# A change to a kernel

A Trainium2 kernel in Tile. Each change is traced through the code before it is run; then its result is given, and at the end why.

## The inputs

From the reference program:

~~~python
D_MODEL = 2048
BATCH = 1
SEQ = 256
DEPTH = 1
MIX_WIDTH = D_MODEL
GDN_HEADS = 8
GDN_HEAD_DIM = 128
GDN_WIDTH = GDN_HEADS * GDN_HEAD_DIM
GDN_CONV = 4
GDN_CHUNK = 64
MOBA_HEADS = 8
MOBA_HEAD_DIM = (MIX_WIDTH - GDN_WIDTH) // MOBA_HEADS
MOBA_WIDTH = MOBA_HEADS * MOBA_HEAD_DIM
MOBA_BLOCK = 256
MOBA_TOPK = 3
MOBA_Q_CHUNK = 32
ROPE_DIM = MOBA_HEAD_DIM // 4
ROPE_THETA = 500000.0
D_FF = 256 * ((8 * D_MODEL // 3 + 255) // 256)
N_MOD = 9
NORM_EPS = 1e-6
IN_COLS = 4 * GDN_WIDTH + 2 * GDN_HEADS + 3 * MOBA_WIDTH
kernel_name = "hymba_gdn_moba_macaron_adaln_block"
_drawn_inputs = setup_inputs
def setup_inputs(seed: int = 0) -> dict:
    key = jax.random.key(seed)
    ks = jax.random.split(key, 24)
    f32 = jnp.float32
    def dense(k, fan_in, shape, gain=1.0):
        return jax.random.normal(k, shape, f32) * (gain * fan_in ** -0.5)
    def gain_vec(k, n):
        return 1.0 + 0.1 * jax.random.normal(k, (DEPTH, n), f32)
    x = jax.random.normal(ks[0], (BATCH, SEQ, D_MODEL), f32)
    c = jax.random.normal(ks[1], (BATCH, D_MODEL), f32)
    w_ada = dense(ks[2], D_MODEL, (DEPTH, D_MODEL, N_MOD * D_MODEL), 0.5)
    b_ada = 0.02 * jax.random.normal(ks[3], (DEPTH, N_MOD * D_MODEL), f32)
    ffn1_pre_g = gain_vec(ks[4], D_MODEL)
    ffn1_post_g = gain_vec(ks[5], D_MODEL)
    ffn1_w_gate = dense(ks[6], D_MODEL, (DEPTH, D_MODEL, D_FF))
    ffn1_w_up = dense(ks[7], D_MODEL, (DEPTH, D_MODEL, D_FF))
    ffn1_w_down = dense(ks[8], D_FF, (DEPTH, D_FF, D_MODEL))
    mix_pre_g = gain_vec(ks[9], D_MODEL)
    mix_post_g = gain_vec(ks[10], D_MODEL)
    w_in = dense(ks[11], D_MODEL, (DEPTH, D_MODEL, IN_COLS))
    gdn_conv_w = dense(ks[12], GDN_CONV, (DEPTH, GDN_CONV, 3 * GDN_WIDTH))
    gdn_a_log = jnp.log(jax.random.uniform(ks[13], (DEPTH, GDN_HEADS), f32, 1.0, 16.0))
    dt = jnp.exp(jax.random.uniform(ks[14], (DEPTH, GDN_HEADS), f32, math.log(1e-3), math.log(1e-1)))
    gdn_dt_bias = dt + jnp.log(-jnp.expm1(-dt))
    gdn_norm_g = gain_vec(ks[15], GDN_HEAD_DIM)
    w_out = dense(ks[16], MIX_WIDTH, (DEPTH, MIX_WIDTH, D_MODEL))
    ffn2_pre_g = gain_vec(ks[17], D_MODEL)
    ffn2_post_g = gain_vec(ks[18], D_MODEL)
    ffn2_w_gate = dense(ks[19], D_MODEL, (DEPTH, D_MODEL, D_FF))
    ffn2_w_up = dense(ks[20], D_MODEL, (DEPTH, D_MODEL, D_FF))
    ffn2_w_down = dense(ks[21], D_FF, (DEPTH, D_FF, D_MODEL))
    return {"x": x, "c": c, "w_ada": w_ada, "b_ada": b_ada,
            "ffn1_pre_g": ffn1_pre_g, "ffn1_post_g": ffn1_post_g,
            "ffn1_w_gate": ffn1_w_gate, "ffn1_w_up": ffn1_w_up, "ffn1_w_down": ffn1_w_down,
            "mix_pre_g": mix_pre_g, "mix_post_g": mix_post_g, "w_in": w_in,
            "gdn_conv_w": gdn_conv_w, "gdn_a_log": gdn_a_log, "gdn_dt_bias": gdn_dt_bias,
            "gdn_norm_g": gdn_norm_g, "w_out": w_out,
            "ffn2_pre_g": ffn2_pre_g, "ffn2_post_g": ffn2_post_g,
            "ffn2_w_gate": ffn2_w_gate, "ffn2_w_up": ffn2_w_up, "ffn2_w_down": ffn2_w_down}
def setup_inputs(seed=0):
    import zlib
    import numpy as np
    out = dict(_drawn_inputs(seed))
    spreads = {}
    factors = {'ffn1_post_g': 3.39, 'ffn2_pre_g': 2.877, 'ffn2_post_g': 3.993}
    for name, (base, spread) in spreads.items():
        noise = np.random.default_rng([zlib.crc32(name.encode()), seed]).standard_normal(out[name].shape)
        drawn = base * np.exp(spread * noise) if base else spread * noise
        out[name] = jnp.asarray(drawn.astype(out[name].dtype))
    for name, factor in factors.items():
        out[name] = (out[name] * factor).astype(out[name].dtype)
    return out
~~~

## The kernel

This version passes the check below. Parts that the changes do not touch are left out, as marked.

~~~python
from contextlib import ExitStack, nullcontext
import numpy as np
import concourse.bass as bass
import concourse.bacc as bacc
import concourse.tile as tile
from concourse import bass_utils, mybir
F32 = mybir.dt.float32
F32R = mybir.dt.float32r
I32 = mybir.dt.int32
BF16 = mybir.dt.bfloat16
AF = mybir.ActivationFunctionType
ALU = mybir.AluOpType
AX = mybir.AxisListType
PSUM = bass.MemoryType.PSUM
P = 128
SEQ = 256
NT = SEQ // P
D = 2048
KC = D // P
NF = 5632 // 512
PARTS = (range(0, 4), range(4, 8), range(8, NF))
W2 = 2 * P
EPS = 1e-6
SCALE = 128.0 ** -0.5
NEG = -1e30
MAGIC1 = float(0x5F3759DF)
MAGIC = float(0x5F3759DF - (3 << 23) - (1 << 31))
LEAD = 14
STEPS = ((0, 2), (2, 5), (5, 8), (8, 12), (12, 16))
DRAIN, EARLY = 2, 1
FILL1, FILL2, FILL3 = 0.56, 0.76, 0.2
RB, WB = 4, 4
NB4, NB2 = 7, 12
WARM, WARM0 = (10, 18), 5
APART = 6
OFF = 16
LAG_G, LAG_ROWS, LAG_SUMS, LAG_TURN = 6, 2, 4, 1
BANKS6 = ["acc"] * 4 + ["mix"] * 2
LEVELS = (2, 4, 8, 16, 32, 64)
C_Z, C_AB, C_MQ, C_MK, C_MV = 3072, 4096, 4112, 5136, 6160
def constants():
    i = np.arange(P)
    f = np.float32
    c = {}
    c["ident"] = np.eye(P)
    c["ones"] = np.ones((P, P))
    c["tri"] = (i[:, None] <= i[None, :])
    c["emask"] = np.where(i[:, None] <= i[None, :], 0.0, NEG)
    c["m1"] = ((i[None, :] % 2 == 1) & (i[:, None] == i[None, :] - 1))
    for s in LEVELS:
        c[f"m{s}"] = ((i[:, None] // s) % 2 == 1) & (i[None, :] // s == i[:, None] // s - 1)
    sm = np.where(i[None, :] <= i[:, None], 0.0, NEG)
    c["smask"] = np.concatenate([sm, np.zeros((P, P)), sm], axis=1)
    inv = 500000.0 ** (-np.arange(0, 32, 2, dtype=np.float32) / np.float32(32))
    ang = np.arange(SEQ, dtype=np.float32)[:, None] * inv.astype(np.float32)[None, :]
    for n, v in (("cos", np.cos(ang)), ("sin", np.sin(ang))):
        c[n] = v.reshape(NT, P, 16).transpose(1, 0, 2).reshape(P, NT * 16)
    off, cols = {}, ([], [])
    for k, v in c.items():
        m = k[0] == "m" or k in ("emask", "smask")
        off[k] = (m, sum(w.shape[1] for w in cols[m]), v.shape[1])
        cols[m].append(v.astype(f))
    full, masks = (np.ascontiguousarray(np.concatenate(w, axis=1)) for w in cols)
    return full, masks.astype(mybir.dt.np(BF16)), off
CONST, MASKS, COFF = constants()
NC = CONST.shape[1]
class Layer:
    def __init__(self, nc, tc, dr):
        self.nc, self.tc, self.dr = nc, tc, dr
        self.jobs, self.credit = [], 0.0
        self.queues = ([], [], [])
        self.done = {}
    def step(self):
        for q in self.queues:
            while q:
                if next(q[0], True):
                    q.pop(0)
                    continue
                break
    def steps_left(self):
        while any(self.queues):
            self.step()
    def split(self, src, hi, lo):
        self.nc.scalar.copy(hi, src)
        return self.nc.vector.tensor_tensor(lo, src, hi.bitcast(F32), op=ALU.subtract)
    def wtile(self, src, extra=()):
        rows, cols = src.shape
        n, h = rows // P, 1024 // cols
        out = []
        for k in range(0, n, h):
            m = min(h, n - k)
            t = self.rawp.tile([P, h, cols], F32, name="raw", tag="raw")[:, :m]
            self.nc.sync.dma_start(t, src[k * P:(k + m) * P].rearrange("(c p) n -> p c n", p=P))
            hi, lo = extra.pop(0)() if extra else (self.wp.tile([P, h, cols], F32R, name="w" + n, tag="w" + n)
                                                   for n in ("hi", "lo"))
            hi, lo = hi[:, :m], lo[:, :m]
            self.low = self.split(t, hi, lo)
            out.append((hi, lo))
            self.fill()
        return lambda c: (out[c // h][0][:, c % h], out[c // h][1][:, c % h])
    def prod(self, out, a, b, first, last):
        mm = self.nc.tensor.matmul
        mm(out, a[0], b[0], start=first, stop=False)
        mm(out, a[0], b[1], start=False, stop=False)
        return mm(out, a[1], b[0], start=False, stop=last)
    def unit(self, acc, rows, src, col, stat, last=1, extra=()):
        rows = list(rows)
        groups = [[r] for r in rows[:-last]] + [rows[-last:]]
        for g in groups:
            ws = [self.wtile(src[r * 512:(r + 1) * 512, col:col + 512], extra) for r in g]
            for t in range(NT):
                s = slice(t * P, (t + 1) * P)
                for r, w in zip(g, ws):
                    for c in range(4):
                        hi, lo = stat(r * 4 + c)
                        self.mm = self.prod(acc[t], (hi[:, s], lo[:, s]), w(c), r == rows[0] and c == 0,
                                            r == rows[-1] and c == 3)
                self.step()
    def bank(self, kind, shape):
        b = self.banks[kind]
        b.append(b.pop(0))
        return self.psum.tile(shape, F32, name=kind, tag=b[-1], bufs=4 if b[-1] == "acc" else 2)
    def new_acc(self, tag=None):
        if tag:
            self.banks["acc"] = [tag] * 2
        return [self.bank("acc", [P, 512]) for _ in range(NT)]
    def h_at(self, k):
        return self.hT[k // 4][0][:, k % 4], self.hT[k // 4][1][:, k % 4]
    def fill(self):
        if self.jobs:
            self.credit += self.rate
            while self.credit >= 1 and self.jobs:
                self.credit -= 1
                self.jobs.pop(0)()
    def after(self, eng):
        done = self.done.pop(eng, None)
        return self.tc.issue_after(done.ins) if done else nullcontext()
    def drain(self):
        while self.jobs:
            self.jobs.pop(0)()
    def ada_piece(self, acc, v, k, h, w, eng):
        n = w.shape[1]
        r, cols = (v * KC + k) * P, slice(h * n, (h + 1) * n)
        eng.dma_start(w, self.dr["w_adaT"][r:r + P, cols])
        self.nc.vector.scalar_tensor_tensor(w, w, 1.0, self.scb[:, cols], op0=ALU.mult, op1=ALU.mult,
                                            accum_out=acc[:, h, k:k + 1])
    def ada_jobs(self, v, ks):
        st, parts = {}, D // self.aw
        def job(k, h):
            def go():
                if (k, h) == (ks[0], 0):
                    st["acc"] = self.sm.tile([P, 2, KC], F32, name="am", tag="am", bufs=1)
                w = self.adap.tile([P, self.aw], F32, name="ada", tag="ada")
                with self.after("dve"), self.tc.issue_after(self.low.ins):
                    self.ada_piece(st["acc"], v, k, h, w, self.nc.gpsimd)
                if (k, h) == (ks[-1], parts - 1):
                    self.fin(v, slice(ks[0], ks[-1] + 1), st["acc"], parts)
            return go
        return [job(k, h) for k in ks for h in range(parts)]
    def k(self, name):
        m, o, n = COFF[name]
        if m:
            return self.masks[:, o:o + n]
        return self.cst[:, o:o + n] if o < W2 else self.mcst[:, o - W2:o - W2 + n]
    def fin(self, v, ks, acc, parts):
        i, m = v // 3, v % 3
        out = (self.sh, self.d, self.gc)[m][i][:, ks]
        at = lambda n: self.bgt[:, n * KC + ks.start:n * KC + ks.stop]
        w = self.nc.vector
        w.tensor_tensor(out, acc[:, 0, ks], at(v), op=ALU.add)
# ... lines 171 to 174 left out
        if m == 2:
            w.scalar_tensor_tensor(out, out, 1.0 if i == 1 else 0.5, at(12 + i), op0=ALU.mult, op1=ALU.mult)
            if ks.stop == KC:
                self.queues[2].append(self.gate_out(i))
    def gate_out(self, i):
        nc = self.nc
        for _ in range(LAG_ROWS):
            yield
        ps = self.bank("ms", [P, P])[:KC]
        nc.tensor.transpose(ps, self.gc[i], self.k("ident"))
        row = self.tmp.tile([P, P], F32, name="grow", **self.junk)[:KC]
        nc.scalar.copy(row, ps)
        nc.gpsimd.dma_start(self.gd[i].rearrange("o (k p) -> (o k) p", p=P), row)
        yield
    def gate_rows(self, i, n):
        G = self.tmp.tile([P, 512], F32, name="G", **self.gtag)
        self.nc.gpsimd.dma_start(G, self.gd[i][:, n * 512:(n + 1) * 512].broadcast_to([P, 512]))
        return G
    def load_c(self):
        rows = [self.tmp.tile([1, D // 2], F32, name="row", tag="t4", bufs=2) for _ in range(2)]
        for h, row in enumerate(rows):
            self.nc.sync.dma_start(row, self.dr["c"][:, h * D // 2:(h + 1) * D // 2])
        return rows
    def spread_c(self, rows):
        nc = self.nc
        one = self.tmp.tile([1, P], F32, name="one", **self.junk)
        nc.vector.memset(one, 1.0)
        for n in range(4):
            ps = self.bank("acc", [P, 512])
            nc.tensor.matmul(ps, one, rows[n // 2][:, n % 2 * 512:n % 2 * 512 + 512], start=True, stop=True)
            nc.scalar.activation(self.scb[:, n * 512:(n + 1) * 512], ps, AF.Silu)
    def rsqrt(self, out, t, tag):
        v = self.nc.vector
        u = self.sm.tile(list(t.shape), F32, name="rq_u", tag=tag)
        v.tensor_scalar(out.bitcast(I32), t.bitcast(I32), 1, None, op0=ALU.logical_shift_right)
        v.tensor_scalar(out.bitcast(I32), out.bitcast(I32), -1.0, MAGIC, op0=ALU.mult, op1=ALU.add)
        for a2 in (64.0, 16.0, 4.0):
            v.scalar_tensor_tensor(u, out, a2, out, op0=ALU.mult, op1=ALU.mult)
            v.tensor_tensor(u, u, t, op=ALU.mult)
            last = v.scalar_tensor_tensor(out, u, 3.0, out, op0=ALU.subtract, op1=ALU.mult)
        return last
    def rsqrt1(self, out, t, tag):
        v = self.nc.vector
        u, tq = (self.sm.tile([P, 1], F32, name="rq_" + n, tag=tag + n) for n in "uq")
        v.tensor_scalar(out.bitcast(I32), t.bitcast(I32), 1, None, op0=ALU.logical_shift_right)
        v.tensor_scalar(out.bitcast(I32), out.bitcast(I32), -1.0, MAGIC1, op0=ALU.mult, op1=ALU.add)
        v.tensor_scalar(tq, t, -2.0 ** -13, None, op0=ALU.mult)
        for sc, c in ((t, 3.0), (t, 12.0), (tq, -3.0 / 32)):
            v.scalar_tensor_tensor(u, out, sc, out, op0=ALU.mult, op1=ALU.mult)
            last = v.scalar_tensor_tensor(out, u, c, out, op0=ALU.subtract, op1=ALU.mult)
        return last
    def rstd(self, parts, n, tag):
        s, r = (self.sm.tile([P, NT], F32, name=tag + m, tag=tag + m) for m in "sr")
        self.nc.vector.tensor_reduce(s, parts, axis=AX.X, op=ALU.add)
        self.nc.vector.tensor_scalar(s, s, 1.0 / n, EPS, op0=ALU.mult, op1=ALU.add)
        for t in range(NT):
            last = self.rsqrt1(r[:, t:t + 1], s[:, t:t + 1], tag)
        return r, last
    def new_h(self):
        self.hT = [[self.hp.tile([P, 4, SEQ], F32R, name=f"h{p}{g}", tag=f"h{p}{g}") for p in "hl"]
                   for g in range(4)]
    def diag(self, dg, t, s, eng=None):
        if eng:
            return eng.activation(dg[:, t], self.k("ident"), AF.Copy, scale=s[:, t:t + 1])
        return self.nc.vector.tensor_scalar(dg[:, t], self.k("ident"), s[:, t:t + 1], None, op0=ALU.mult)
    def warm(self, i):
        h = self.hT[3][0]
        with self.tc.issue_after(self.mm.ins):
            ps = self.bank("ms", [P, 512])
            for n in range(WARM[i]):
                self.nc.tensor.matmul(ps, h[:, 0, :P], h[:, 0:2], start=True, stop=True)
    def make_h(self, i, terms, ks, ts=range(NT)):
        nc = self.nc
        s = slice(ts[0] * P, (ts[-1] + 1) * P)
        for j in range(ks[0] // 2, ks[-1] // 2 + 1):
            kk = [k for k in ks if k // 2 == j]
            m = len(kk)
            full = self.tmp.tile([P, 2, SEQ], F32, name="hfull", **self.junk)
            ps = self.bank("ms", [P, 2, SEQ])
            for e, k in enumerate(kk):
                for t in ts:
                    out = ps[:, e, t * P:(t + 1) * P]
                    if len(terms[0]) == 1:
                        self.mm = nc.tensor.transpose(out, terms[0][0](t, k), self.k("ident"))
                        continue
                    for n, (src, dg) in enumerate(terms):
                        nc.tensor.matmul(out, src(t, k), dg[:, t], start=n == 0, stop=n == len(terms) - 1)
            for e, k in enumerate(kk):
                act = nc.scalar.activation(full[:, e, s], ps[:, e, s], AF.Identity, bias=self.sh[i][:, k:k + 1],
                                           scale=self.d[i][:, k:k + 1])
            hi, lo = (a[:, kk[0] % 4:kk[0] % 4 + m, s] for a in self.hT[kk[0] // 4])
            nc.vector.tensor_copy(hi, full[:, :m, s])
            last = nc.vector.tensor_tensor(lo, full[:, :m, s], hi.bitcast(F32), op=ALU.subtract)
        return act, last
    def square_sum(self, src, acc):
        junk = self.tmp.tile([P, 512], F32, name="junk", **self.junk)
        self.nc.scalar.activation(junk, src, AF.Square, accum_out=acc)
    def stats(self):
        return self.sm.tile([P, 4, NT, 4], F32, name="stats", tag="stats")
    def x_squares(self, st):
        for n in range(4):
            for t in range(NT):
                self.square_sum(self.x[:, t, n * 512:(n + 1) * 512], st[:, 3, t, n:n + 1])
                yield
    def y_block(self, n, t, y, src, st, G, nxt):
        v = self.nc.vector
        self.square_sum(src, st[:, 0, t, n:n + 1])
        if not nxt and n == 3:
            self.G3 = G
            return
        v.tensor_tensor(y, src, G, op=ALU.mult)
        if nxt:
            junk = self.tmp.tile([P, 512], F32, name="junk", **self.junk)
            self.cross = v.scalar_tensor_tensor(junk, y, 2.0, self.x[:, t, n * 512:(n + 1) * 512], op0=ALU.mult,
                                                op1=ALU.mult, accum_out=st[:, 1, t, n:n + 1])
            self.square_sum(y, st[:, 2, t, n:n + 1])
    def finish(self, i, ys, st, first=None):
# ... lines 292 to 296 left out
        def add(n, t):
            return v.scalar_tensor_tensor(x(n, t), ys[n][:, t], r[:, t:t + 1], x(n, t), op0=ALU.mult, op1=ALU.add)
        if first is None:
            r = self.sm.tile([P, NT], F32, name="ry", tag="ry")
            for t in range(NT):
                rt = r[:, t:t + 1]
                a = self.sm.tile([P, 1], F32, name="ra", tag="ra")
# ... lines 304 to 306 left out
                self.rsqrt1(rt, a, "ra")
                aside = (2, 3) if t == 0 else (0,)
                for n in range(4) if t == 0 else (1, 2, 0, 3):
                    if n in aside:
                        u = self.tmp.tile([P, 512], F32, name="ry", tag="t4", bufs=2)
                        nc.scalar.activation(u, ys[n][:, t], AF.Copy, scale=rt)
                        nc.gpsimd.tensor_tensor(x(n, t), x(n, t), u, op=ALU.add)
                    else:
                        add(n, t)
                    nc.sync.dma_start(self.dr["out"][t * P:(t + 1) * P, n * 512:(n + 1) * 512], x(n, t))
            return
        r, r2, rr = (self.sm.tile([P, NT], F32, name=m, tag=m) for m in ("fr", "fr2", "frr"))
        dg = self.tmp.tile([P, 2, NT, P], F32, name="dg", **self.junk)
        for t in range(NT):
            su, b = (self.sm.tile([P, 4], F32, name=m, tag=m) for m in ("su", "sb"))
            a = self.sm.tile([P, 1], F32, name="fa", tag="fa")
# ... lines 323 to 341 left out
        self.new_h()
        src, col = first
        acc = self.new_acc("acc")
        ends, mms, w = {-1: (act, done)}, [], {}
        def held(*after):
            st = ExitStack()
            for i in after:
                st.enter_context(self.tc.issue_after(i.ins))
            return st
        def chunk(k, ts):
            n = k // 4
            if n and k % 4 == 0:
                with held(self.cross if k == 4 and ts[0] == 0 else ends[k - 5][1]):
                    for t in ts:
                        add(n, t)
                        xs[t] = self.tmp.tile([P, 512], F32, name="xs", **self.gtag)
                        nc.scalar.activation(xs[t], x(n, t), AF.Copy, scale=r2[:, t:t + 1])
            with held(*mms[-1:]):
                ends[k] = self.make_h(i + 1, (xsk,) if n else (xk, yk), (k,), ts)
        def weights(p):
            with held(*ends[p * 2 - 1] if 0 < p < 4 else ()):
                w[p] = self.wtile(src[p * W2:(p + 1) * W2, col:col + 512])
        def products(k, ts):
            hi, lo = self.h_at(k)
            for t in ts:
                s = slice(t * P, (t + 1) * P)
                mm = self.prod(acc[t], (hi[:, s], lo[:, s]), w[k // 2](k % 2), k == 0, k == KC - 1)
            mms.append(mm)
        todo = [(k, (t,)) for t in range(NT) for k in range(APART)] + [(k, range(NT)) for k in range(APART, KC)]
        for m in range(len(todo) + 2):
            if m < len(todo):
                k, ts = todo[m]
                chunk(k, ts)
                if k % 2 == 0 and k // 2 not in w:
                    weights(k // 2)
            if m > 1:
                products(*todo[m - 2])
        dve = ends[KC - 1][1]
        with self.tc.issue_after(dve.ins):
            for t in range(NT):
                self.done["dve"] = add(0, t)
        return acc
    def ffn(self, i, wg, wu, wd, start=None, first=None):
        nc = self.nc
        units = [(m, n) for n in range(NF) for m in "gu"]
        src = {"g": wg, "u": wu}
        gT = {}
        def product(u, acc, place=None):
            m, n = u
            if m == "g":
                gT[n] = sl = place or self.tmp.tile([P, NT, 512], F32, name="silu", tag="t4", bufs=2)
                for t in range(NT):
                    nc.scalar.activation(sl[:, t], acc[t], AF.Silu)
                return
            sl = gT[n]
            for t in range(NT):
                nc.vector.tensor_tensor(sl[:, t], sl[:, t], acc[t], op=ALU.mult)
        def turn(n):
            sl, pss = gT[n], []
            for j in range(2):
                ps = self.bank("ms", [P, 2, SEQ])
                for e in range(2):
                    for t in range(NT):
                        c = j * 2 + e
                        nc.tensor.transpose(ps[:, e, t * P:(t + 1) * P], sl[:, t, c * P:(c + 1) * P], self.k("ident"))
                pss.append(ps)
            hi = self.gp.tile([P, 4, SEQ], F32R, name="ghi", tag="ghi")
            lo = self.gp.tile([P, 4, SEQ], F32R, name="glo", tag="glo")
            for j, ps in enumerate(pss):
                jj = slice(j * 2, j * 2 + 2)
                self.split(ps, hi[:, jj], lo[:, jj])
            gT[n] = (hi, lo)
        def ring():
            return [self.gp.tile([P, 2, 512], F32R, name="w" + n, tag="g" + n) for n in ("hi", "lo")]
        def piece():
            t = self.adap.tile([P, 2, 2, 512], F32R, name="wada", tag="ada")
            return t[:, 0], t[:, 1]
        def later(n):
            for _ in range(LAG_TURN):
                yield
            turn(n)
        ys = [None] * 4
        st = self.stats()
        lead = self.lead(units[:LEAD], src, start, product, turn) if start else ()
        for nth, blocks in enumerate(PARTS):
            for n in blocks:
                if (("u", n) in lead):
                    if nth:
                        turn(n)
                    continue
                for m in "gu":
                    acc, first = first or self.new_acc(), None
                    if (m, n) != units[0]:
                        self.unit(acc, range(4), src[m], n * 512, self.h_at)
                    product((m, n), acc)
                self.queues[1].append(later(n))
            last = nth == len(PARTS) - 1
            base = blocks[0]
            stat = lambda k: (gT[base + k // 4][0][:, k % 4], gT[base + k // 4][1][:, k % 4])
            if last and i < 2:
                self.queues[0].append(self.x_squares(st))
            for n in range(4):
                acc = self.new_acc()
                if last:
                    G = self.gate_rows(i, n)
                end = last and n == 3
                self.unit(acc, range(len(blocks)), wd[base * 512:], n * 512, stat, 3 if end else 1,
                          [ring, piece] if end else [])
                if nth == 0:
                    ys[n] = self.tmp.tile([P, NT, 512], F32, name=f"y{n}", tag=f"y{n}")
                for t in range(NT):
                    y = ys[n][:, t]
                    if nth == 0:
                        nc.scalar.copy(y, acc[t])
                        continue
                    to = y if not last or i == n - 1 == 2 else self.tmp.tile([P, 512], F32, name="ysum", **self.junk)
                    self.tail = nc.vector.tensor_tensor(to, y, acc[t], op=ALU.add)
                    if last:
                        self.y_block(n, t, y, to, st, G, i < 2)
        return ys, st
    def lead(self, units, src, start, product, turn):
        nc = self.nc
        kept = {units[0]: self.new_acc("mix")}
        part = {}
        for n, u in enumerate(units[1:]):
            pool, tag = (self.gp, "glo" if n % 2 else "ghi") if n < 8 else (self.tmp, f"y{n - 8}")
            part[u] = pool.tile([P, NT, 512], F32, name="part", tag=tag)
        start.h(*STEPS[0])
        with self.tc.issue_after(self.mm.ins):
            ps = self.bank("ms", [P, 512])
            for n in range(WARM0):
                nc.tensor.matmul(ps[:, :SEQ], self.k("ident"), self.scb[:, :SEQ], start=True, stop=True)
        for nth, (k0, k1) in enumerate(STEPS):
            if k1 < KC:
                start(*STEPS[nth + 1])
                self.rate = len(self.jobs) / ((len(units) - DRAIN) * ((k1 - k0 + 1) // 2))
            else:
                self.plan((2, 4, 3), FILL1)
                units = units[2:10] + units[:2] + units[10:]
            for m, u in enumerate(units):
                if k1 < KC:
                    if m == len(units) - DRAIN:
                        self.drain()
                    if m == len(units) - EARLY:
                        start.h(*STEPS[nth + 1])
                w = self.wtile(src[u[0]][k0 * P:k1 * P, u[1] * 512:(u[1] + 1) * 512])
                acc = kept.get(u) or self.new_acc("acc")
                first = u in part or k0 == 0
                for t in range(NT):
                    s = slice(t * P, (t + 1) * P)
                    for k in range(k0, k1):
                        hi, lo = self.h_at(k)
                        self.prod(acc[t], (hi[:, s], lo[:, s]), w(k - k0), first and k == k0,
                                  k == (k1 if u in part else KC) - 1)
                    if u in part:
                        pt = part[u][:, t]
                        if k0 == 0:
                            nc.scalar.copy(pt, acc[t])
                        else:
                            nc.vector.tensor_tensor(pt, pt, acc[t], op=ALU.add)
                if k1 == KC:
                    here = u in part and u[1] in PARTS[0]
                    product(u, [part[u][:, t] for t in range(NT)] if u in part else acc, part[u] if here else None)
                    if u[0] == "u" and u[1] in PARTS[0]:
                        turn(u[1])
        self.banks["acc"] = BANKS6[:]
        return units
    def tok_unit(self, col):
        acc = self.new_acc()
        self.unit(acc, range(4), self.dr["w_in"], col, self.h_at)
        return acc
    def conv_unit(self, which, half):
        nc = self.nc
        pre = self.tmp.tile([P, 4, SEQ], F32, name="qkv"[which] + "T", tag="b4", bufs=NB4)
        for c in range(4):
            col = which * 1024 + half * 512 + c * P
            w = self.wtile(self.dr["w_in"][:, col:col + P])
            ps = self.bank("acc", [P, SEQ])
            for k in range(KC):
                self.prod(ps, w(k), self.h_at(k), k == 0, k == KC - 1)
                if k % 8 == 7:
                    self.step()
            o = (which * 8 + half * 4 + c) * 4
            cw = lambda j: self.conv[:, o + j:o + j + 1]
            nc.scalar.activation(pre[:, c], ps, AF.Copy, scale=cw(3))
            for j in range(1, 4):
                nc.vector.scalar_tensor_tensor(pre[:, c, j:], ps[:, :SEQ - j], cw(3 - j), pre[:, c, j:],
                                               op0=ALU.mult, op1=ALU.add)
        nc.scalar.activation(pre, pre, AF.Silu)
        return pre
    def norm_sums(self, t, ss):
        nc = self.nc
        sq = self.tmp.tile([P, 4, SEQ], F32, name="sq", tag="b4", bufs=NB4)
        nc.scalar.activation(sq, t, AF.Square)
        for _ in range(LAG_SUMS):
            yield
        ps = self.bank("ms", [P, NT, 4])
        for u in range(NT):
            for c in range(4):
                nc.tensor.matmul(ps[:, u, c:c + 1], sq[:, c, u * P:(u + 1) * P], self.k("ones")[:, 0:1],
                                 start=True, stop=True)
        nc.vector.tensor_scalar(ss, ps, EPS, None, op0=ALU.add)
        yield
    def gates(self):
        nc = self.nc
        v = nc.vector
        one = lambda shp, n: self.yp.tile(shp, F32, name=n)
        S = [P, NT, 8]
        self.beta, g, G, t, e, p = (one(S, n) for n in ("beta", "g", "G", "gt", "ge", "gp_"))
        w = self.tmp.tile([P, KC, 16], F32, name="wab", tag="b2", bufs=NB2)
        nc.gpsimd.dma_start(w, self.dr["w_ab"].rearrange("p (k n) -> p k n", n=16))
        adt = self.adt
        nc.gpsimd.dma_start(adt, self.dr["adt"].broadcast_to([P, 16]))
        ab = self.tmp.tile([P, KC, 32], F32R, name="ab", tag="b2", bufs=NB2)
        self.split(w, ab[:, :, 0:16], ab[:, :, 16:32])
        yield
        ps = self.bank("ms", [P, SEQ])
        for k in range(KC):
            nc.tensor.matmul(ps[0:32], ab[:, k], self.h_at(k)[0], start=k == 0, stop=False, skip_group_check=True)
        for k in range(KC):
            nc.tensor.matmul(ps[0:16], ab[:, k, 0:16], self.h_at(k)[1], start=False, stop=k == KC - 1,
                             skip_group_check=True)
        r = self.tmp.tile([P, SEQ], F32, name="abT", tag="b2", bufs=NB2)[0:32]
        nc.scalar.copy(r, ps[0:32])
        yield
        ps = self.bank("ms", [P, NT, 32])
        for u in range(NT):
            nc.tensor.transpose(ps[:, u], r[:, u * P:(u + 1) * P], self.k("ident")[0:32, 0:32])
        ab2 = one([P, NT, 32], "ab2")
        nc.scalar.copy(ab2, ps)
        v.tensor_tensor(ab2[:, :, 0:16], ab2[:, :, 0:16], ab2[:, :, 16:32], op=ALU.add)
        ps = ab2
# ... lines 574 to 579 left out
        v.scalar_tensor_tensor(e, t, -1.0, t, op0=ALU.mult, op1=ALU.max)
        last = nc.scalar.activation(e, e, AF.Exp, scale=-1.0)
        v.tensor_scalar(p, e, 2.0, None, op0=ALU.add)
        v.reciprocal(p, p)
# ... lines 584 to 590 left out
        v.scalar_tensor_tensor(t, e, 2.0, t, op0=ALU.mult, op1=ALU.add)
        with self.tc.issue_after(last.ins):
            nc.scalar.activation(adt[:, 0:8], adt[:, 0:8], AF.Exp)
        v.scalar_tensor_tensor(g, t, -1.0, adt[:, None, 0:8].to_broadcast(S), op0=ALU.mult, op1=ALU.mult)
# ... lines 595 to 597 left out
        for u in range(NT):
            nc.tensor.matmul(ps[:, u], self.k("tri"), g[:, u], start=True, stop=True)
        v.tensor_copy(G, ps)
        eG = one([P, 8], "eG")
# ... lines 602 to 604 left out
    def z_unit(self, half, z, acc=None):
        nc = self.nc
        acc = acc or self.tok_unit(C_Z + half * 512)
        for t in range(NT):
            nc.scalar.activation(z[:, t].rearrange("p h d -> p (h d)"), acc[t], AF.Silu)
            nc.vector.tensor_tensor(z[:, t], z[:, t], self.ng[:, None, :].to_broadcast([P, 4, P]), op=ALU.mult)
    def gdn(self, half, qT, kT, vT, ssq, ssk, o):
        nc = self.nc
        v = nc.vector
        mm = nc.tensor.matmul
        hs = slice(half * 4, half * 4 + 4)
        B4 = [P, 4, P]
        sm = lambda n, shp=(P, NT, 4): self.sm.tile(list(shp), F32, name=n, tag=n)
        b2 = lambda n: self.tmp.tile(B4, F32, name=n, tag="b2", bufs=NB2)
# ... lines 619 to 622 left out
        def each(lhs, rhs):
            ps = ms()
            for p in range(4):
                mm(ps[:, p], lhs(p), rhs(p), start=True, stop=True)
            return ps
        def flip(src):
            ps = ms()
            for p in range(4):
                nc.tensor.transpose(ps[:, p], src(p), ident)
            return ps
        at = lambda t: lambda p: t[:, p]
        E, L, T, M, X = ([b2(n) for _ in range(NT)] for n in ("E", "L", "T", "M", "X"))
# ... lines 635 to 662 left out
        for s in LEVELS:
            for u in range(NT):
                nc.scalar.copy(M[u], flip(at(T[u])))
            if s == LEVELS[1]:
                self.rsqrt(rq, ssq, "nu")
# ... lines 668 to 680 left out
        kt, w0 = b2("ktok"), b2("w0")
        nc.scalar.copy(kt, flip(lambda p: kT[:, p, tok[0]]))
        v.tensor_tensor(w0, each(at(T[0]), at(vd[0])), bc(B[:, 0]), op=ALU.mult)
        yield
# ... lines 685 to 688 left out
        S = b2("S")
        nc.scalar.copy(S, each(at(kt), at(w0)))
        yield
        R, Q = b2("R"), b2("Q")
# ... lines 693 to 716 left out
    def kb(self, name):
        return self.k(name)[:, None, :].to_broadcast([P, 4, P])
    def gdn_gate(self, half, o, z):
# ... lines 720 to 724 left out
        for u in range(NT):
            ps = self.bank("ms", [P, 4, P])
            for p in range(4):
                nc.tensor.transpose(ps[:, p], o[:, u, p], self.k("ident"))
            s = slice(u * P, (u + 1) * P)
            self.split(ps, hi[:, :, s], lo[:, :, s])
        yield
    def rope_unit(self, col, name):
        nc = self.nc
        v = nc.vector
        acc = self.tok_unit(col)
        r = self.tmp.tile([P, NT, 4, P], F32, name=name + "r", tag="b4", bufs=NB4)
        for t in range(NT):
            nc.scalar.copy(r[:, t].rearrange("p h d -> p (h d)"), acc[t])
            a = acc[t].rearrange("p (h d) -> p h d", h=4)
            u = self.sm.tile([P, 4, 4, 16], F32, name="ru", tag="ru")
# ... lines 741 to 749 left out
    def moba(self, half, raw, V):
        nc = self.nc
        v = nc.vector
        mm = nc.tensor.matmul
        hi, lo = self.yT[2 + half]
        part = (slice(0, P), slice(P, 3 * P))
        ident = self.k("ident")
        ms = lambda n: self.bank("ms", [P, n])
        b2 = lambda n: self.tmp.tile([P, 3 * P], F32, name=n, tag="b2", bufs=NB2)
        qk = []
        for r in raw:
            t = self.tmp.tile([P, 4, SEQ], F32, name="mt", tag="b4", bufs=NB4)
            for j in range(2):
                ps = self.bank("ms", [P, 2, SEQ])
                for e in range(2):
                    for u in range(NT):
                        nc.tensor.transpose(ps[:, e, u * P:(u + 1) * P], r[:, u, j * 2 + e], ident)
                nc.scalar.copy(t[:, j * 2:j * 2 + 2], ps)
            qk.append(t)
            yield
        kT, qT = qk
        st = [{} for _ in range(4)]
        def scores(p):
            ps = ms(3 * P)
            mm(ps[:, 0:P], qT[:, p, 0:P], kT[:, p, 0:P], start=True, stop=True)
            mm(ps[:, P:3 * P], qT[:, p, P:2 * P], kT[:, p], start=True, stop=True)
            s = st[p]["s"] = b2("S")
            v.tensor_tensor(s, ps, self.k("smask"), op=ALU.add)
            nb = st[p]["nb"] = self.sm.tile([P, 2], F32, name="nb", tag="nb")
            for t in range(NT):
                v.tensor_reduce(nb[:, t:t + 1], s[:, part[t]], axis=AX.X, op=ALU.max)
            v.tensor_scalar(nb, nb, -SCALE, None, op0=ALU.mult)
        def soft(p):
            s, nb = st[p]["s"], st[p]["nb"]
            den = self.sm.tile([P, 2], F32, name="den", tag="den")
            for t in range(NT):
                nc.scalar.activation(s[:, part[t]], s[:, part[t]], AF.Exp, bias=nb[:, t:t + 1], scale=SCALE,
                                     accum_out=den[:, t:t + 1])
            v.reciprocal(den, den)
            for t in range(NT):
                v.tensor_scalar(s[:, part[t]], s[:, part[t]], den[:, t:t + 1], None, op0=ALU.mult)
        def turn(p):
            s = st[p]["s"]
            ps = ms(3 * P)
            for b in range(3):
                nc.tensor.transpose(ps[:, b * P:(b + 1) * P], s[:, b * P:(b + 1) * P], ident)
            pt = st[p]["pt"] = b2("PT")
            nc.scalar.copy(pt, ps)
        def values(p):
            pt = st[p]["pt"]
            ps = ms(SEQ)
            mm(ps[:, 0:P], V[:, 0, p], pt[:, 0:P], start=True, stop=True)
            mm(ps[:, P:], V[:, 0, p], pt[:, P:2 * P], start=True, stop=False)
            mm(ps[:, P:], V[:, 1, p], pt[:, 2 * P:], start=False, stop=True)
            self.split(ps, hi[:, p], lo[:, p])
        stages = (scores, soft, turn, values)
# ... lines 806 to 810 left out
    def mixer(self, acc):
        nc = self.nc
        self.adt = self.yp.tile([P, 16], F32, name="adt")
        self.yT = [[self.yp.tile([P, 4, SEQ], F32R, name=f"yt{p}{g}") for p in "hl"] for g in range(4)]
        self.masks = self.yp.tile([P, MASKS.shape[1]], BF16, name="masks")
        nc.gpsimd.dma_start(self.masks, self.dr["masks"])
        self.mcst = self.yp.tile([P, NC - W2], F32, name="mcst")
        nc.gpsimd.dma_start(self.mcst, self.dr["const"][:, W2:])
        self.conv = self.yp.tile([P, 96], F32, name="convw")
        nc.gpsimd.dma_start(self.conv, self.dr["conv"])
        self.ng = self.yp.tile([P, P], F32, name="ng")
        nc.gpsimd.dma_start(self.ng, self.dr["ng"].broadcast_to([P, P]))
        t4 = lambda n: self.tmp.tile([P, NT, 4, P], F32, name=n, tag="b4", bufs=NB4)
# ... lines 824 to 827 left out
        for half in range(2):
            ssk, ssq = (self.sm.tile([P, NT, 4], F32, name="ss", tag="ss", bufs=4) for _ in range(2))
# ... lines 830 to 838 left out
        for half in range(2):
# ... lines 840 to 842 left out
            V = t4("V")
            for t in range(NT):
                nc.scalar.copy(V[:, t].rearrange("p h d -> p (h d)"), acc[t])
            qb.append(self.moba(half, (kr, qr), V))
        z1 = t4("z1")
# ... lines 848 to 853 left out
        for n in range(4):
            acc = self.new_acc()
            G = self.gate_rows(1, n)
            self.unit(acc, (0, 2, 3, 1), self.dr["w_out"], n * 512, stat, 2 if n == 3 else 1)
            y = self.tmp.tile([P, NT, 512], F32, name=f"y{n}", tag="b4", bufs=NB4)
            ys.append(y)
# ... lines 860 to 862 left out
    def pools(self, st, names):
        for n, (bufs, space) in names.items():
            kw = {"space": space} if space else {}
            setattr(self, n, st.enter_context(self.tc.tile_pool(name=n, bufs=bufs, reuse_waits="tile", **kw)))
    def run(self, stages=3):
        nc, tc, dr = self.nc, self.tc, self.dr
        with ExitStack() as st:
# ... lines 870 to 872 left out
            self.bgt = self.cp.tile([P, 15 * KC], F32, name="bgt")
            self.cst = self.cp.tile([P, W2], F32, name="cst")
            self.x = self.cp.tile([P, NT, D], F32, name="x")
            self.scb = self.cp.tile([P, D], F32, name="scb")
            self.sh, self.d, self.gc = ([self.cp.tile([P, KC], F32, name=f"{n}{i}") for i in range(3)]
                                        for n in ("sh", "d", "gc"))
            self.pools(st, {"dramp": (1, bass.MemoryType.DRAM)})
            self.gd = [self.dramp.tile([1, D], F32, name=f"gd{i}") for i in range(3)]
            with ExitStack() as s1:
                self.aw = D
                self.pools(s1, {"gp": (4, None), "adap": (2, None), "tmp": (1, None)})
                self.gp.tile([P, OFF], F32, name="off", bufs=1)
                self.junk = {"tag": "junk", "bufs": 3}
                self.gtag = {"tag": "G", "bufs": 2}
                def start(k0, k1):
                    self.jobs = [f for v in (1, 0) for f in self.ada_jobs(v, range(k0, k1))]
                row = self.load_c()
                nc.sync.dma_start(self.cst, dr["const"][:, :W2])
                nc.sync.dma_start(self.bgt, dr["bg"])
                k0, k1 = STEPS[0]
                am = self.tmp.tile([P, 512], F32, name="am0", **self.gtag)
                am = am[:, :4 * KC].rearrange("p (v h k) -> p v h k", v=2, h=2)
                xs = self.sm.tile([P, NT, 2], F32, name="xs", tag="xs")
                first = [(v, k) for v in (1, 0) for k in range(k0, k1)]
                def pieces(h):
                    for n, (v, k) in enumerate(first):
                        if h and n > 1:
                            w = self.adap.tile([P, D], F32, name="ada0", tag="ada")[:, :D // 2]
                        else:
                            w = self.gp.tile([P, D // 2], F32, name="ada0", tag="ghi" if n % 2 else "glo")
                        self.ada_piece(am[:, v], v, k, h, w, nc.sync)
# ... lines 904 to 907 left out
                junk = self.gp.tile([P, D // 2], F32, name="sq", tag="ghi")
                for t in range(NT):
                    for h in range(2):
                        nc.scalar.activation(junk, self.x[:, t, h * D // 2:(h + 1) * D // 2], AF.Square,
                                             accum_out=xs[:, t, h:h + 1])
                r, last = self.rstd(xs, D, "rx")
                with tc.issue_after(last.ins):
                    pieces(1)
                for v in (1, 0):
                    self.fin(v, slice(k0, k1), am[:, v], 2)
                self.new_h()
                def h(k0, k1):
                    xs = self.tmp.tile([P, NT, 512], F32, name="xs", tag="t4", bufs=2)
                    for t in range(NT):
                        nc.scalar.activation(xs[:, t, :(k1 - k0) * P], self.x[:, t, k0 * P:k1 * P], AF.Copy,
                                             scale=r[:, t:t + 1])
                    self.make_h(0, ((lambda t, k: xs[:, t, (k - k0) * P:(k - k0 + 1) * P],),), range(k0, k1))
                start.h = h
                ys, st = self.ffn(0, dr["w1g"], dr["w1u"], dr["w1d"], start)
                acc = self.finish(0, ys, st, (dr["w_in"], C_Z) if stages > 1 else None)
                if stages == 1:
                    return
            with ExitStack() as s2:
# ... lines 931 to 935 left out
                ys, st = self.mixer(acc)
                acc = self.finish(1, ys, st, (dr["w2g"], 0) if stages > 2 else None)
                if stages == 2:
                    return
            with ExitStack() as s3:
# ... lines 941 to 943 left out
                self.gp.tile([P, OFF], F32, name="off", bufs=1)
                self.junk = {"tag": "junk", "bufs": 3}
                self.gtag = {"tag": "G", "bufs": 2}
                self.plan((8,), FILL3)
                ys, st = self.ffn(2, dr["w2g"], dr["w2u"], dr["w2d"], first=acc)
                self.finish(2, ys, st)
    def plan(self, vs, rate):
        self.jobs, self.rate, self.credit = [], rate * 1024 / self.aw, 0.0
        for v in vs:
            self.jobs += self.ada_jobs(v, range(KC))
def kernel(x, c, w_ada, b_ada, ffn1_pre_g, ffn1_post_g, ffn1_w_gate, ffn1_w_up, ffn1_w_down,
           mix_pre_g, mix_post_g, w_in, gdn_conv_w, gdn_a_log, gdn_dt_bias, gdn_norm_g, w_out,
# ... lines 956 to 959 left out
    ins = {
# ... lines 961 to 965 left out
        "w_in": a(n(w_in)[0]), "w_out": a(n(w_out)[0]),
        "w_ab": a(n(w_in)[0][:, C_AB:C_MQ].reshape(KC, P, 16).transpose(1, 0, 2).reshape(P, KC * 16)),
        "conv": a(n(gdn_conv_w)[0].reshape(4, 24, P).transpose(2, 1, 0).reshape(P, 96)),
        "adt": a(np.concatenate([n(gdn_a_log), n(gdn_dt_bias)], axis=1)),
        "ng": a(n(gdn_norm_g)), "const": CONST, "masks": MASKS,
    }
    nc = bacc.Bacc("TRN2", target_bir_lowering=False, num_devices=1)
    dr = {k: nc.dram_tensor(k, v.shape, BF16 if k == "masks" else F32, kind="ExternalInput").ap()
          for k, v in ins.items()}
    dr["out"] = nc.dram_tensor("out", (SEQ, D), F32, kind="ExternalOutput").ap()
# ... lines 976 to 980 left out
~~~

## The check

Each version is built for the chip and then run in the instruction-level simulator with its race detector on. The run must end, and the outputs must be finite and agree with the reference within bounds. A version can fail by a data race, a semaphore race, a deadlock, NaN or inf, wrong values, a read of memory that it has not written, or a refusal by the build. The simulator fills memory that was never written with NaN and refuses most reads of bytes that still belong to an earlier tile. Tile gives a tile its slot at its first write; tiles of one tag take their slots in the order in which the code first writes them, while other ready work may be reordered; a deadlock over slots is found when the kernel is built.

## Change 1, to the kernel above

~~~diff
--- before.py
+++ after.py
@@ -27,7 +27,7 @@
 MAGIC = float(0x5F3759DF - (3 << 23) - (1 << 31))
 LEAD = 14
 STEPS = ((0, 2), (2, 5), (5, 8), (8, 12), (12, 16))
-DRAIN, EARLY = 2, 1
+DRAIN, EARLY = 3, 2
 FILL1, FILL2, FILL3 = 0.56, 0.76, 0.2
 RB, WB = 4, 4
 NB4, NB2 = 7, 12
@@ -98,11 +98,12 @@
             out.append((hi, lo))
             self.fill()
         return lambda c: (out[c // h][0][:, c % h], out[c // h][1][:, c % h])
-    def prod(self, out, a, b, first, last):
-        mm = self.nc.tensor.matmul
-        mm(out, a[0], b[0], start=first, stop=False)
-        mm(out, a[0], b[1], start=False, stop=False)
-        return mm(out, a[1], b[0], start=False, stop=last)
+    def prod(self, out, a, b, first, last, seeded=False):
+        def mm(x, y, start=False, stop=False):
+            return self.nc.tensor.matmul(out, x, y, start=start, stop=stop, skip_group_check=seeded)
+        mm(a[0], b[0], start=first)
+        mm(a[0], b[1])
+        return mm(a[1], b[0], stop=last)
     def unit(self, acc, rows, src, col, stat, last=1, extra=()):
         rows = list(rows)
         groups = [[r] for r in rows[:-last]] + [rows[-last:]]
@@ -462,7 +463,7 @@
     def lead(self, units, src, start, product, turn):
         nc = self.nc
         kept = {units[0]: self.new_acc("mix")}
-        part = {}
+        part, seeds = {}, units[1::2]
         for n, u in enumerate(units[1:]):
             pool, tag = (self.gp, "glo" if n % 2 else "ghi") if n < 8 else (self.tmp, f"y{n - 8}")
             part[u] = pool.tile([P, NT, 512], F32, name="part", tag=tag)
@@ -486,22 +487,26 @@
                         start.h(*STEPS[nth + 1])
                 w = self.wtile(src[u[0]][k0 * P:k1 * P, u[1] * 512:(u[1] + 1) * 512])
                 acc = kept.get(u) or self.new_acc("acc")
-                first = u in part or k0 == 0
+                seeded = u in part and k0 > 0 and (u in seeds or k1 == KC)
+                if seeded:
+                    for t in range(NT):
+                        nc.scalar.copy(acc[t], part[u][:, t])
+                first = (u in part or k0 == 0) and not seeded
                 for t in range(NT):
                     s = slice(t * P, (t + 1) * P)
                     for k in range(k0, k1):
                         hi, lo = self.h_at(k)
                         self.prod(acc[t], (hi[:, s], lo[:, s]), w(k - k0), first and k == k0,
-                                  k == (k1 if u in part else KC) - 1)
-                    if u in part:
+                                  k == (k1 if u in part else KC) - 1, seeded)
+                    if u in part and k1 < KC:
                         pt = part[u][:, t]
-                        if k0 == 0:
+                        if k0 == 0 or seeded:
                             nc.scalar.copy(pt, acc[t])
                         else:
                             nc.vector.tensor_tensor(pt, pt, acc[t], op=ALU.add)
                 if k1 == KC:
                     here = u in part and u[1] in PARTS[0]
-                    product(u, [part[u][:, t] for t in range(NT)] if u in part else acc, part[u] if here else None)
+                    product(u, acc, part[u] if here else None)
                     if u[0] == "u" and u[1] in PARTS[0]:
                         turn(u[1])
         self.banks["acc"] = BANKS6[:]
~~~

### Trace

1. The hunks, in order.
   - `DRAIN, EARLY = 3, 2`: the ada jobs are drained at unit 11 of 14 instead of 12, and `start.h` runs at unit 12 instead of 13. It touches `hT`, tag `t4` (xs) and bank tag `ms`.
   - `prod` gains `seeded`, which becomes `skip_group_check`; the three matmuls otherwise keep their operands.
   - `seeds = units[1::2]`: the seven "u" units.
   - `lead` loop: for some units ScalarE copies `part[u][:, t]` into PSUM `acc[t]`, and the matmuls then run with `start=False`.
   - Writeback: none in the last step; elsewhere a ScalarE copy for seeded units or a DVE add for the rest.
   - `product(u, acc, ...)`: the last step now consumes PSUM `acc` rather than the SBUF `part`.

2. DRAIN and EARLY. At m = 11 `self.drain()` empties the jobs, and at m = 12 `start.h(*STEPS[nth + 1])` follows, so `fin` is still issued before the h that uses `sh` and `d`. The rate divisor becomes 11 * pieces, and the drain takes any remainder. Does an earlier h overwrite something still read? The steps use disjoint k ranges, (0,2), (2,5) and so on, and `make_h` writes only those columns of `hT`. Units 12 and 13 of the present step read k0..k1 only. This closes.

3. `prod`. For an unseeded call the flags are first/False/False and then last, as before. `mm(a[0], b[1])` defaults to start=False, stop=False. Operand order is unchanged.

4. Does a matmul with start=False add to a ScalarE seed? The Trainium skill's PSUM page says ScalarE writes neither set nor clear the written bits, so the seed survives only where an earlier matmul left the bit set, and it warns that only a zero seed is safe in either state. The state has to be traced.
   - In step k0 = 0 `seeded` is false. The 13 part units take 26 `acc` tiles over 4 slots, each opened with start=True on a 128-column stationary and 512 moving columns. That is a full bank on all four quadrants, so every bit ends set.
   - Later unseeded units clear and set the full bank again. Seeded ones set without clearing.
   - `kept` lives under tag `mix`; transposes, `warm` and h use `ms`. No partial writer touches an `acc` bank during `lead`.

   Every seed is therefore added to, and the arithmetic is right.

5. Legality of the copies. ScalarE writes fp32 to PSUM at whole words, which is allowed. In `product`, `tensor_tensor(sl, sl, acc[t])` has one PSUM input, within the limit of one. `part[u]` was written in step k0 = 0 under that name before any seed reads it.

6. Middle trip, k0 = 2. Unit (u,0) seeds, accumulates and copies back; unit (g,1) starts fresh and is added by DVE. Both free `acc` after the writeback, with no dependence on another pool. This closes.

7. Last step, k0 = 12 and k1 = 16. The order is `units[2:10] + units[:2] + units[10:]`: g1 u1 g2 u2 g3 u3 g4 u4 g0 u0 g5 u5 g6 u6. What frees `acc` here? Before the change, the DVE add into `part` freed it. Now only `nc.scalar.activation(sl[:, t], acc[t], AF.Silu)` for g and the DVE multiply for u do. The destination of the silu is `place or self.tmp.tile(..., tag="t4", bufs=2)`.
   - g1, g2, g3: `here` is true, so the destination is `part[u]` and no slot is needed.
   - g4: 4 is outside `PARTS[0]`, so it takes t4 slot A.
   - g0: not in `part`, so it takes t4 slot B. After u0, `turn(0)` reads it and B is free.
   - g5: takes B.
   - g6: needs a third live t4 tile. A and B hold `gT[4]` and `gT[5]`.

8. When do A or B come free? `gT[4]` is last read by `turn(4)`, called in `ffn` only at `if nth: turn(n)` with nth = 1. Can the scheduler bring it forward? `turn(4)` transposes into `ms` and then splits into new `ghi` and `glo` tiles, so the question is whether those slots are free. The `gp` pool has 4 slots per tag. Turns 1, 2, 3 and 0 have filled all four of `ghi` and all four of `glo`, and `turn(4)` needs a fifth of each.

   The `ghi` tiles are read by `stat` in every one of the four down-projection units of nth = 0. So those slots free only after the matmuls of down units n = 0, 1, 2 and 3.

   Correction to the phrase "last read by `turn(4)`": its transposes need only `ms` banks, which has 2. `turn(4)` makes two `ms` tiles, j = 0 and 1, covering all four c blocks. Those could be issued before the splits if both banks were free. That possibility is tested in step 10.

9. What do the down units need? After `lead`, `self.banks["acc"] = BANKS6[:]`. Rotation gives n = 0 tags acc, acc; n = 1 acc, acc; n = 2 mix, mix; n = 3 acc, acc. Tag `acc` has 4 slots. g6 has seeded two and u6 has seeded two, and their first writes precede those of n = 0 in tag order. g6's pair is released by silu(g6), which waits for t4. u6's pair is released by `tensor_tensor(sl[:, t], sl[:, t], acc[t])` on `gT[6]`, which needs silu(g6) first. All four `acc` banks are held, so the first matmul of n = 0 cannot get a bank.

10. The escape of step 8. Could `turn(4)`'s transposes run early, in both `ms` banks, and release slot A? They come in program order after all of nth = 0, including its `ms` users. `queues[1]` is not filled by the lead blocks in nth = 0, since `continue` skips it. The ada jobs planned with `plan((2, 4, 3), FILL1)` end in `fin`, whose v = 2 job queues `gate_out(0)`, a `ms` user behind steps of the blocked units. A tag's tiles are first written in code order, so if that `gate_out` bank is written inside nth = 0, it sits before `turn(4)`'s `ms` tiles. At rate 0.56 * 1024 / 2048 = 0.28 per piece, the 16 jobs of v = 2 need about 57 pieces. The last lead step supplies 14 * 2 = 28, and down units supply 8 each, so the sixteenth job falls in the fourth down unit, and `gate_out(0)` comes in or soon after nth = 0. TensorE's own order also matters: matmuls start in program order once issued, and n = 0's precede the transposes unless the scheduler moves the transposes ahead. The escape requires a reordering across four whole units and is unlikely.

11. Did the old code have the same knot? There silu(g6) also waited for t4, but its input sat in `part`, tag y3, and the `acc` banks were already free. Down units 0 to 3 could finish their matmuls, free `ghi`, let `turn(4)` run and release slot A. Only the copy into `ys[3]` waited for y3. No cycle, so the old staging in SBUF was what broke it.

12. Weighing. Seeding is sound on the bits and the operands are legal. The cycle is: n = 0 waits for an `acc` bank, the bank for silu(g6), silu(g6) for t4, t4 for `turn(4)`, and `turn(4)` for the `ghi`/`glo` slots and its place behind the down units that n = 0 begins. This is a slot cycle that the build would meet before any simulation. The forecast is a deadlock; the remaining doubt is the scheduler hoisting of step 10.

Verdict before the run: it deadlocks (chance of passing: 10 in 100).

### Result

The version deadlocked.

~~~text
DeadlockException: Deadlock detected!
Tile silu_2893 (needed by I-2894, InstActivation from kernel.py::395) is waiting for a slot of tag 't4' of pool 'tmp' (bufs=2); all of that tag's slots are held by silu_2614, silu_2805.
Tile acc_2938 (needed by I-2955, InstMatmult from kernel.py::103) is waiting for a slot of tag 'acc' (without tag= or offset=, a tile's tag is its name) of pool 'psum' (bufs=4); all of that tag's slots are held by acc_2865, acc_2866, acc_2908, acc_2909.
Tile ada_3146 (needed by I-3147, InstDMACopy from kernel.py::145) is waiting for a slot of tag 'ada' (without tag= or offset=, a tile's tag is its name) of pool 'adap' (bufs=2); all of that tag's slots are held by ada_3021, ada_3066.
Tile whi_3017 (needed by I-3019, InstTensorCopy from kernel.py::84) is waiting for a slot of tag 'whi' (without tag= or offset=, a tile's tag is its name) of pool 'wp' (bufs=4); all of that tag's slots are held by whi_2942, whi_2951, whi_2981, whi_2987.
Tile raw_3098 (needed by I-3099, InstDMACopy from kernel.py::93) is waiting for a slot of tag 'raw' (without tag= or offset=, a tile's tag is its name) of pool 'rawp' (bufs=4); all of that tag's slots are held by raw_3015, raw_3024, raw_3054, raw_3060.
If the tiles on a line above must be live at the same time, raise bufs= for their tag or give some of them another tag.
  line 981, in kernel: with tile.TileContext(nc) as tc:
~~~

## Trying a fix

Steps 7 to 9 found this cycle. silu_2893 is g6; silu_2614 and silu_2805 are g4 and g5 on both `t4` slots. acc_2865, acc_2866 belong to g6 and acc_2908, acc_2909 to u6; acc_2938 is down unit 0. The repair gives g6 tag `y4`, free once u6 is seeded.

~~~diff
--- before.py
+++ after.py
@@ -507,5 +507,8 @@
                 if k1 == KC:
                     here = u in part and u[1] in PARTS[0]
-                    product(u, acc, part[u] if here else None)
+                    place = part[u] if here else None
+                    if u == units[-2]:
+                        place = self.tmp.tile([P, NT, 512], F32, name="silu", tag="y4")
+                    product(u, acc, place)
                     if u[0] == "u" and u[1] in PARTS[0]:
                         turn(u[1])
~~~

The seeds of u6 need only two further `acc` banks and free its `y4` tile, so silu(g6) and the multiply of u6 can release all four banks before down unit 0. The new tile has the shape of the old one, adding no space. It waits for a later ScalarE copy, but the message already shows the u6 banks taken while g6 waited. Seeded sums carry the main doubt. Chance of passing: 84 in 100.

The patched version passed the check.

The pass confirms the `y4` place for g6, and with it the seeded sums; the patched version was not run on a chip. It cures the slot cycle and keeps every seed and the PSUM source of `product`. What it adds is a wait: the Silu of g6 now starts only after the seed copies of u6 have read `part`. The run does not prove the `DRAIN, EARLY` hunk alone.

## Why change 1 failed

The rule that decides is that a slot is given at a tile's first write and held until its readers and writers finish. It is a builder rule, its first half stated with the check, and it is borne out by the message. Before the change the sums of g6 and u6 sat in `part`, so their banks were free after the DVE add into `part`, and a Silu that waited for `t4` held up neither g6's banks nor u6's.

On a chip. The build stops while the instructions are being ordered, so no program exists and nothing reaches a chip.

The trace in hindsight. The forecast was right, and by the right cause. Steps 7 and 9 decided it.

Step 12 is wrong where it lets the `ghi` and `glo` slots keep `t4` held. As step 8 says in its correction, the last readers of `gT[4]` are the transposes of `turn(4)`, which need only `ms` banks.

What holds those transposes is the order of the `ms` tiles, which step 10 leaves as an if. The sixteenth job of v = 2 falls on piece 58, the sixth piece of the fourth down unit, and `gate_out(0)` does its work on the third `self.step()` after it, still inside that unit. Its `ms` tile is therefore first written before those of `turn(4)`. Its transpose reads `gc[0]`, which needs ada jobs placed behind weight splits of the blocked down units. So the escape was closed, not merely unlikely. This link is read from the code: the message names neither `ms` nor `turn(4)`.

Step 1 is loose on the writeback: in step k0 = 0 no unit is seeded, and all `part` units are written by a ScalarE copy. The first result settles the doubt of step 10: the build did not escape by moving the transposes of `turn(4)` ahead. The patched version passed with its seeds in place, which agrees with step 4.

To carry over. When a change lets a consumer read PSUM directly instead of a staged SBUF copy, check whether that consumer's destination must wait for a slot that only later work on the same PSUM tag can free.
